# A change to a kernel

A Trainium2 kernel in raw Bass. Each change is traced through the code before it is run; then its result is given, and at the end why.

## The inputs

From the reference program:

~~~python
D_MODEL = 2048
BATCH = 1
SEQ = 512
DEPTH = 1
D_MIX = D_MODEL
SSM_WIDTH = D_MIX // 2
SSM_GROUP = 16
SSM_GROUPS = SSM_WIDTH // SSM_GROUP
SSM_STATE = 64
SSM_CHUNK = 128
DIFF_WIDTH = D_MIX // 4
DIFF_HEADS = 4
DIFF_HEAD_DIM = DIFF_WIDTH // (2 * DIFF_HEADS)
DIFF_V_DIM = 2 * DIFF_HEAD_DIM
XATTN_WIDTH = D_MIX - SSM_WIDTH - DIFF_WIDTH
XATTN_HEADS = 4
XATTN_HEAD_DIM = XATTN_WIDTH // XATTN_HEADS
MEM_TOKENS = 256
ROPE_THETA = 10000.0
Q_BLOCK = 128
NORM_EPS = 1e-6
MASK_VALUE = -1e30
_first_inputs = first_inputs
_narrow_inputs = first_inputs
DEPTH_2 = 2
CTX_LEN = 256
GRID_W = 64
D_MIX_2 = D_MODEL
HEAD_DIM = 128
ATTN_W = D_MIX_2 // 2
N_HEADS = ATTN_W // HEAD_DIM
N_KV_HEADS = 2
GQA_GROUP = N_HEADS // N_KV_HEADS
KV_W = N_KV_HEADS * HEAD_DIM
POOL_W = D_MIX_2 // 4
POOL_WINDOWS = (2, 4, 8, 16)
POOL_GROUPS = len(POOL_WINDOWS)
POOL_GC = POOL_W // POOL_GROUPS
FOURIER_W = D_MIX_2 - ATTN_W - POOL_W
FOURIER_GROUPS = 4
OFF_Q = 0
OFF_K = OFF_Q + ATTN_W
def setup_inputs(seed=0):
    out = dict(first_inputs(seed))
    for name, value in second_inputs(seed + 1).items():
        if name != "x":
            out[name + "_2"] = value
    return out
def setup_inputs(seed=0):
    import zlib
    import numpy as np
    out = dict(_drawn_inputs(seed))
    spreads = {}
    factors = {'b_glu': 4.925,
     'c_2': 8.0,
     'ctx_2': 8.0,
     'c_ctx_2': 8.0,
     'ada_w_2': 8.0,
     'ada_b_2': 53.067,
     'norm_g_2': 8.0,
     'w_in_2': 8.0,
     'q_norm_g_2': 64.0,
     'k_norm_g_2': 64.0,
     'pool_w_2': 8.0,
     'pool_scale_2': 8.0,
     'fourier_w_2': 8.0,
     'w_out_2': 8.0,
     'final_norm_g_2': 7.946}
    for name, (base, spread) in spreads.items():
        noise = np.random.default_rng([zlib.crc32(name.encode()), seed]).standard_normal(out[name].shape)
        drawn = base * np.exp(spread * noise) if base else spread * noise
        out[name] = __import__('jax').numpy.asarray(drawn.astype(out[name].dtype))
    for name, factor in factors.items():
        out[name] = (out[name] * factor).astype(out[name].dtype)
    return out
~~~

## The kernel

This version passes the check below. Parts that the changes do not touch are left out, as marked.

~~~python
import math
from contextlib import ExitStack
import numpy as np
import concourse.bass as bass
from concourse import mybir
F32 = mybir.dt.float32
F32R = mybir.dt.float32r
I32 = mybir.dt.int32
ALU = mybir.AluOpType
ACT = mybir.ActivationFunctionType
AX = mybir.AxisListType
P = 128
D = 2048
KC = D // P
T = 512
CT = 256
# ... lines 17 to 19 left out
IN2 = 4608 // P
SSM_TILES = 32
SSM_CH = 8
# ... lines 23 to 28 left out
COLS = {}
# ... lines 30 to 39 left out
        self.h, self.base = handle, CREDIT
    def at(self, n):
        return self.base + n
class Steps:
    def __init__(self, eng, count):
        self.eng, self.count = eng, count
# ... lines 46 to 71 left out
        self.count.base = self.n
def first(i):
    return isinstance(i, int) and i == 0
def row(ap, n):
    if isinstance(n, int):
        return ap[n]
    return ap[bass.ds(n, 1)].rearrange("a p n -> (a p) n")
def program(nc, cp, const, rope2, cn_sn, cs, invcnt, pos, x_in, mem_in, ctx_in, w_in, w_mem, w_glu,
            w_out, w_in2, w_out2, ada_w, ssm_b, ssm_c, pool_w, four_w, out):
    ctx = ExitStack()
    with ctx:
# ... lines 83 to 85 left out
        def count(name):
            counts.append(Count(ctx.enter_context(nc.semaphore(name))))
            return counts[-1]
# ... lines 89 to 92 left out
        w_hi = sb("w_hi", [P, 2, D], F32R)
        w_lo = sb("w_lo", [P, 2, D], F32R)
        raw = sb("raw", [P, 4, D])
# ... lines 96 to 126 left out
        raw_full = [count(f"raw_full{i}") for i in range(4)]
        hi_done, lo_done = count("hi_done"), count("lo_done")
        w_used = count("w_used")
# ... lines 130 to 150 left out
             "four_done", "pooled", "pool_done", "p_tanh", "f_tanh", "pool_out", "four_out", "resid_in", "resid_out",
             "mixd_in", "mixd_hi", "mixd_lo"))
# ... lines 153 to 158 stand in the diff
            "v_copied", "res_done", "res_hi", "res_lo", "gate_tanh"))
        row_out = [count(f"row_out{i}") for i in range(4)]
# ... lines 161 to 166 left out
        half_used, half_hi, half_lo, quarter_lo = (count(n) for n in ("half_used", "half_hi", "half_lo", "quarter_lo"))
        row_sums, sums_read, inverted = count("row_sums"), count("sums_read"), count("inverted")
# ... lines 169 to 175 stand in the diff
            stage_w = sum(b - a for a, b in segs)
            off = [sum(b - a for a, b in segs[:q]) for q in range(len(segs))]
            def accs(par):
                return [bank(2 * par + q)[:, 0:b - a] for q, (a, b) in enumerate(segs)]
            def stage(par):
                return xw[:, stage_at + par * stage_w:stage_at + (par + 1) * stage_w]
            def loop(st, body, lag=False):
                if side:
# ... lines 184 to 187 left out
            def rest(st, work):
                for n in range(nslot, nslot + side.extra):
                    work(st, n)
            with nc.Block() as block:
                @block.sync
                def _(sp):
                    def body(i):
                        for j in range(4):
                            n = 4 * i + j
                            sp.wait_ge(hi_done.h, hi_done.at(n - 3))
                            sp.wait_ge(lo_done.h, lo_done.at(n - 3))
                            if not (primed and first(i)):
                                sp.dma_start(raw[:, j, 0:size], wslot(n)).then_inc(raw_full[j].h, 16)
# ... lines 201 to 211 left out
                    for j in range(4 if then else 0):
                        sp.wait_ge(hi_done.h, hi_done.at(nslot - 3 + j))
                        sp.wait_ge(lo_done.h, lo_done.at(nslot - 3 + j))
                        sp.dma_start(raw[:, j, :], then(j)).then_inc(raw_full[j].h, 16)
# ... lines 216 to 225 left out
                    if side:
                        rest(sp, side.sync)
                @block.scalar
                def _(act):
                    st = Steps(act, va)
                    def read_out(n, par):
                        for e in blocks:
                            b = n * per_slot + e
                            act.wait_ge(w_used.h, w_used.at(b + 1))
                            if act_out:
                                act_out(st, b, accs((par * per_slot + e) % 2))
                            else:
                                act.wait_ge(stored[par].h, stored[par].at(4 * (n - par) if not isinstance(n, int) else 16 * (n // 4)))
                                for q, a in enumerate(accs(par % 2)):
                                    s = stage(par)[:, off[q]:off[q] + segs[q][1] - segs[q][0]]
                                    ins = act.activation(s, a, ACT.Copy)
                                ins.then_inc(staged.h, 1)
# ... lines 243 to 251 stand in the diff
                                side.scalar(act, n)
                    loop(st, body)
                    if ahead:
                        act.wait_ge(raw_full[0].h, raw_full[0].at(16 * (iters + 1)))
                        act.wait_ge(w_used.h, w_used.at(nslot - 1))
                        act.activation(w_hi[:, 0, :], raw[:, 0, :], ACT.Copy).then_inc(hi_done.h, 1)
                    if act_out or store:
                        read_out(nslot - 1, 3)
                    if side:
                        rest(act, side.scalar)
                    st.end()
                @block.vector
                def _(dve):
                    st = Steps(dve, vv)
                    def read_out(n, par):
                        for e in blocks:
                            vec_out(st, n * per_slot + e, accs((par * per_slot + e) % 2))
# ... lines 269 to 277 stand in the diff
                                side.vector(st, n)
                    loop(st, body, lag=True)
                    if ahead:
                        dve.wait_ge(hi_done.h, hi_done.at(nslot + 1))
                        dve.tensor_tensor(w_lo[:, 0, :], raw[:, 0, :], w_hi[:, 0, :].bitcast(F32), ALU.subtract).then_inc(lo_done.h, 1)
                    if vec_out:
                        read_out(nslot - 1, 3)
                    if side:
                        rest(st, side.vector)
                    st.end()
                if side:
                    @block.gpsimd
                    def _(pool):
                        side.gpsimd(pool)
                @block.tensor
                def _(pe):
                    def body(i):
                        for j in range(4):
                            n = 4 * i + j
                            pe.wait_ge(lo_done.h, lo_done.at(n + 1))
                            for e in blocks:
# ... lines 299 to 306 left out
                                for k in range(nk):
                                    wh = w_hi[:, j % 2, (e * nk + k) * P:(e * nk + k + 1) * P]
                                    wl = w_lo[:, j % 2, (e * nk + k) * P:(e * nk + k + 1) * P]
                                    for q, (lo, hi) in enumerate(segs):
# ... lines 311 to 313 left out
                                ins.then_inc(w_used.h, 1)
                            if side:
                                side.tensor(pe, n)
                    loop(Steps(pe, vp), body)
            for r in raw_full:
                r.base += 16 * iters
            hi_done.base += nslot
            lo_done.base += nslot
            w_used.base += nslot * per_slot
# ... lines 323 to 325 left out
                    s.base += 16 * iters
            elif vec_out:
# ... lines 328 to 336 stand in the diff
            x_k = [xw[:, k * T:(k + 1) * T] for k in range(KC)]
            mem_k = [xw[:, KC * T + k * CT:KC * T + (k + 1) * CT] for k in range(KC)]
            e_sb = xw[:, n_st * 160:n_st * (160 + 2 * (S_FINE + S_TURNS))].rearrange("p (t c n) -> p t c n", t=n_st, c=2)
            rms, rms_m = wide[:, 0:T], wide[:, T:T + CT]
            side = raw[:, 2:4, :].rearrange("p a n -> p (a n)")
            names = ("dt", "lrdt", "th", "k", "r", "r2", "s", "c", "are", "aim", "den", "nr", "t1", "t2", "zr", "zi",
                     "nzi", "wr", "wi", "wr2", "wi2", "mask")
            v = {name: side[:, q * n_st:(q + 1) * n_st] for q, name in enumerate(names)}
            v["zr"], v["zi"], v["nzi"] = z_at
            big = [side[:, 704 + q * 512:1216 + q * 512] for q in range(2)]
            sq = [side[:, D + q * T:D + (q + 1) * T] for q in range(4)]
            sqm = [side[:, D + q * CT:D + (q + 1) * CT] for q in range(4)]
            stg = [side[:, D + 1024 + q * T:D + 1024 + (q + 1) * T] for q in range(2)]
# ... lines 350 to 360 left out
            with nc.Block() as block:
                @block.sync
                def _(sp):
# ... lines 364 to 366 left out
                    for n in range(2):
                        sp.dma_start(raw[:, n, :], w_in[n]).then_inc(raw_full[n].h, 16)
# ... lines 369 to 373 left out
                    for n in range(2, tiles + 2):
                        sp.wait_ge(hi_done.h, hi_done.at(n - 1))
                        sp.wait_ge(lo_done.h, lo_done.at(n - 1))
                        if n < tiles:
                            sp.dma_start(raw[:, n % 2, :], w_in[n]).then_inc(raw_full[n % 2].h, 16)
                        else:
                            sp.dma_start(raw[:, n % 2, :], then(n % 2)).then_inc(raw_full[n % 2].h, 16)
# ... lines 381 to 387 left out
                        if n == 7:
# ... lines 389 to 393 left out
                            sp.dma_start(raw[:, 2, :], then(2)).then_inc(raw_full[2].h, 16)
# ... lines 395 to 401 left out
                def _(act):
                    credit(act, 0)
                    act.wait_ge(m1.h, m1.at(16))
                    c0 = COLS["cond"]
                    act.activation(ccol[:].rearrange("p k s -> p (k s)"), cv[:, c0:c0 + 32], ACT.Tanh, scale=0.5).then_inc(m4.h, 1)
# ... lines 407 to 416 left out
                    def high(n):
                        act.wait_ge(raw_full[n % 2].h, raw_full[n % 2].at(16 * (n // 2 + 1)))
                        if n == 2:
                            act.wait_ge(half_used.h, half_used.at(1))
                            act.activation(w_hi[:, 0, 0:D // 2], raw[:, 0, 0:D // 2], ACT.Copy).then_inc(half_hi.h, 1)
                            act.wait_ge(w_used.h, w_used.at(1))
# ... lines 423 to 476 left out
                def _(dve):
# ... lines 478 to 602 left out
                    c0 = COLS["cond"]
# ... lines 604 to 701 left out
        def ssm_and_conditions(then):
            slots, chunks = SSM_TILES, SSM_CH
# ... lines 704 to 725 left out
            with nc.Block() as block:
                @block.sync
                def _(sp):
# ... lines 729 to 771 left out
                    for q in range(2):
                        sp.wait_ge(stored[q].h, stored[q].at(16 * slots // 2))
# ... lines 774 to 811 left out
                def _(act):
                    def out_(n):
                        act.wait_ge(w_used.h, w_used.at(n + 1))
                        act.wait_ge(stored[n % 2].h, stored[n % 2].at(16 * (n // 2)))
                        act.activation(stg[n % 2], acc, ACT.Copy).then_inc(staged.h, 1)
                    def y_copy(c):
                        act.wait_ge(pair_used.h, pair_used.at(2 * c + 2))
                        act.wait_ge(stored[2].h, stored[2].at(16 * c))
                        act.activation(yst, y_ps, ACT.Copy).then_inc(y_out.h, 1)
                    def ada_copy(z):
                        act.wait_ge(ada_used.h, ada_used.at(KC * (z + 1)))
                        act.wait_ge(ada_turned.h, ada_turned.at(z))
                        act.activation(ada_sb, ada_ps[z % 2], ACT.Copy).then_inc(ada_copied.h, 1)
                    def table(n):
# ... lines 826 to 829 left out
                        for s in range(4):
# ... lines 831 to 838 left out
                            act.activation(gt[0][:, 0:m], er, ACT.Copy, scale=w_re)
                            act.activation(gt[1][:, 0:m], ei, ACT.Copy, scale=w_im)
                            act.activation(gt[2][:, 0:m], er, ACT.Copy, scale=w_im)
                            act.activation(gt[3][:, 0:m], ei, ACT.Copy, scale=w_re).then_inc(turn_in.h, 1)
                    for n in range(slots):
                        i, j = divmod(n, 4)
                        act.wait_ge(raw_full[0].h, raw_full[0].at(16 * (n + 1)))
                        act.wait_ge(w_used.h, w_used.at(n - 1))
                        act.activation(w_hi[:, n % 2, :], raw[:, 0, :], ACT.Copy).then_inc(hi_done.h, 1)
# ... lines 848 to 851 left out
                            y_copy(i - 1)
# ... lines 853 to 858 stand in the diff
                def _(dve):
# ... lines 860 to 879 left out
                    for n in range(slots):
                        i, j = divmod(n, 4)
                        dve.wait_ge(hi_done.h, hi_done.at(n + 1))
                        dve.tensor_tensor(w_lo[:, n % 2, :], raw[:, 0, :], w_hi[:, n % 2, :].bitcast(F32),
                                          ALU.subtract).then_inc(lo_done.h, 1)
# ... lines 885 to 910 left out
                        dve.wait_ge(st.sem, st.now)
# ... lines 912 to 917 stand in the diff
                @block.tensor
                def _(pe):
# ... lines 920 to 935 left out
                    for n in range(slots):
# ... lines 937 to 947 left out
                        for r in range(per):
                            m = per * n + r
                            z, k = m // KC, m % KC
                            pe.wait_ge(raw_full[1 + r].h, raw_full[1 + r].at(16 * (n + 1)))
# ... lines 952 to 959 left out
                        pe.wait_ge(lo_done.h, lo_done.at(n + 1))
# ... lines 961 to 967 left out
                        ins.then_inc(w_used.h, 1)
# ... lines 969 to 1045 left out
        def glu():
# ... lines 1047 to 1058 left out
            with nc.Block() as block:
# ... lines 1060 to 1098 left out
                def _(act):
                    def split(n):
# ... lines 1101 to 1107 stand in the diff
                        act.wait_ge(w_used.h, w_used.at(b + 1))
                        act.wait_ge(m2.h, m2.at(b - 1))
                        act.activation(sg[b % 2], bank(b % 2), ACT.Tanh, scale=0.5, bias=col("b_glu", b)).then_inc(m1.h, 1)
                        act.wait_ge(m2.h, m2.at(b + 1))
                        act.activation(h_hi[:, b, 0:T], sg[b % 2], ACT.Copy, scale=0.125).then_inc(m3.h, 1)
                        if b in (3, 4):
                            l = b - 3
                            act.wait_ge(chan_done.h, chan_done.at(l + 1))
                            act.wait_ge(lo_done.h, lo_done.at(1))
                            for z in range(2):
                                ins = act.activation(fm[l][:, :, z, :], bank(2 + 2 * l + z).rearrange("p (g d) -> p g d", g=4), ACT.Copy)
# ... lines 1119 to 1124 left out
                def _(dve):
                    st = Steps(dve, vv)
                    def split(n):
# ... lines 1128 to 1134 stand in the diff
                        dve.wait_ge(m1.h, m1.at(b + 1))
                        s_ = sg[b % 2]
# ... lines 1137 to 1143 left out
                def _(pe):
                    for b in range(8):
                        n = b // 2
                        pe.wait_ge(lo_done.h, lo_done.at(n + 1))
                        pe.wait_ge(m1.h, m1.at(b - 1))
                        for k in range(8):
                            o = (b % 2) * 1024 + k * P
                            wh, wl = w_hi[:, n % 2, o:o + P], w_lo[:, n % 2, o:o + P]
# ... lines 1152 to 1154 left out
                        ins.then_inc(w_used.h, 1)
# ... lines 1156 to 1175 left out
        def layer_attention(l, then):
# ... lines 1177 to 1197 left out
            with nc.Block() as block:
                @block.sync
                def _(sp):
                    for i in range(HEADS2):
# ... lines 1202 to 1213 left out
                            sp.wait_ge(res_lo.h, res_lo.at(pairs * (i - 1)))
                        sp.dma_start(g_sb[i % 2][:, 0:width], proj2[28 + i][:, 0:width]).then_inc(loaded[5 + i % 2].h, 16)
# ... lines 1216 to 1222 stand in the diff
                        i, q0, k0, nk = of(g)
                        kv = i // group
# ... lines 1225 to 1247 left out
                    def weighted(pr):
# ... lines 1249 to 1251 left out
                        pe.wait_ge(res_done.h, res_done.at(pr - 1))
# ... lines 1253 to 1271 left out
                def _(pool):
# ... lines 1273 to 1276 left out
                    def low(pr):
                        i, q0, k0, nk = of(2 * pr)
                        pool.wait_ge(res_hi.h, res_hi.at(pr + 1))
# ... lines 1280 to 1289 left out
                def _(act):
# ... lines 1291 to 1296 left out
                    def v_out(kv):
                        act.wait_ge(m3.h, m3.at(kv + 1))
                        act.wait_ge(o_ready.h, o_ready.at(kv * group * pairs))
                        act.activation(v_sb, t_ps[:, 0:W].rearrange("p (c d) -> p c d", d=P), ACT.Copy).then_inc(v_copied.h, 1)
# ... lines 1301 to 1370 left out
        def middle_attention(then):
            H = 4
            D_UNITS, UNITS = 4 * H, 8 * H
            def at(n):
                return xw[:, n * T:(n + 1) * T]
# ... lines 1376 to 1404 left out
            with nc.Block() as block:
# ... lines 1406 to 1535 left out
                def _(pool):
# ... lines 1537 to 1560 left out
                    def low_mem(pr):
                        j, c0 = pr // 2, (pr % 2) * CT
                        pool.wait_ge(res_hi.h, res_hi.at(pr + 1))
# ... lines 1564 to 1577 left out
                def _(act):
# ... lines 1579 to 1590 left out
                    def v_out(i):
                        n = T if i < H else CT
                        act.wait_ge(m3.h, m3.at(i + 1))
                        act.wait_ge(o_ready.h, o_ready.at(4 * (i - 1) if i <= H else D_UNITS + 2 * (i - 1 - H)))
                        act.activation(v_sb[i % 2][:, 0:n], x_ps[:, 0:n], ACT.Copy).then_inc(v_copied.h, 1)
# ... lines 1596 to 1604 left out
                    def read_out(g):
                        pr, o = (g - D_UNITS) // 2, (g % 2) * P
                        act.wait_ge(t_ready.h, t_ready.at(g + 1))
                        act.wait_ge(o_ready.h, o_ready.at(D_UNITS + pr - 1))
                        act.activation(wt[pr % 2].rearrange("p (c n) -> p c n", c=2)[:, :, o:o + P],
                                       t_ps[:, 0:CT].rearrange("p (c n) -> p c n", c=2), ACT.Copy).then_inc(t_out.h, 1)
                    def high_diff(j):
                        act.wait_ge(d_done.h, d_done.at(j + 1))
                        act.activation(h_hi[:, 8 + j, 0:T], gate[j], ACT.Copy).then_inc(mixd_hi.h, 1)
                    def high_mem(pr):
                        j, c0 = pr // 2, (pr % 2) * CT
                        act.wait_ge(res_done.h, res_done.at(pr + 1))
                        act.activation(h_hi[:, 12 + j, c0:c0 + CT], gate[H + j][:, c0:c0 + CT], ACT.Copy).then_inc(res_hi.h, 1)
# ... lines 1618 to 1621 left out
                    for g in range(UNITS):
# ... lines 1623 to 1627 left out
                        if 0 < g <= D_UNITS:
                            square(g - 1)
                        if g == D_UNITS:
# ... lines 1631 to 1637 left out
                            gate_tanh_of(i)
                        if g - 1 in back:
# ... lines 1640 to 1645 stand in the diff
                    st = Steps(dve, vv)
                    def rope(i, z):
# ... lines 1648 to 1665 left out
                    def weights(g):
# ... lines 1667 to 1695 left out
                    def result_mem(pr):
                        j, c0 = pr // 2, (pr % 2) * CT
                        dve.wait_ge(o_ready.h, o_ready.at(D_UNITS + pr + 1))
                        dve.wait_ge(silu_done.h, silu_done.at(H + j + 1))
                        x = gate[H + j][:, c0:c0 + CT]
                        dve.scalar_tensor_tensor(x, o_ps[pr % 2][:, 0:CT], 0.5, x, ALU.mult, ALU.mult).then_inc(res_done.h, 1)
# ... lines 1702 to 1712 left out
                    for g in range(UNITS):
# ... lines 1714 to 1722 left out
                        if 0 < g <= D_UNITS:
                            rows(g - 1)
                        if g == D_UNITS:
                            first_inv = inv[:, :, 0]
                            dve.wait_ge(sq_done.h, sq_done.at(D_UNITS))
# ... lines 1728 to 1730 left out
                        if g == D_UNITS + 1:
# ... lines 1732 to 1738 left out
                            silu(i)
                        if g in back:
# ... lines 1741 to 1746 stand in the diff
                         (loaded[5], 32), (loaded[6], 32), (gate_in[0], 32), (gate_in[1], 32), (gate_in[2], 32), (gate_in[3], 32),
                         (rot_done, 2 * H), (roped, 2 * H), (q_done, 4 * H), (s_ready, UNITS), (neg_max, UNITS),
# ... lines 1749 to 1755 stand in the diff
        def context_high(act, k, src, l):
            act.wait_ge(ctx_scaled.h, ctx_scaled.at(k + 1))
# ... lines 1758 to 1762 left out
        class ContextPrepare:
# ... lines 1764 to 1805 left out
            def end(self):
                for c in (ctx_sq, ctx_added, ctx_scaled, ctx_hi, ctx_low):
# ... lines 1808 to 1814 stand in the diff
                    (lambda a, b: xk[:, n, a:b])
            def act_out(st, n, accs):
# ... lines 1817 to 1819 left out
            def vec_out(st, n, accs):
                dve = st.eng
                dve.wait_ge(w_used.h, w_used.at(n + 1))
                if gate_layer is not None and isinstance(n, int):
                    dve.wait_ge(resid_in.h, resid_in.at(64))
                for q, (a, b) in enumerate(segs):
                    x = xrow(n)(a, b)
                    if gate_layer is None:
                        ins = dve.tensor_copy(x, accs[q])
                    else:
                        if isinstance(n, int):
                            g = mods[:, gate_layer, 32 + n, q:q + 1]
                        else:
                            g = mods[:].rearrange("p l k s -> p (l k s)")[:, bass.ds(n * 2 + gate_layer * 96 + 64 + q, 1)]
# ... lines 1834 to 1849 left out
            def reload(sp):
                for q in range(4):
                    sp.dma_start(xk[:, 4 * q:4 * q + 4, :], resid[4 * q:4 * q + 4].rearrange("k p n -> p k n")).then_inc(resid_in.h, 16)
            def load_context(sp):
                for q in range(4):
# ... lines 1855 to 1861 stand in the diff
            if keeps:
                resid_out.base += 16 * KC
            if gate_layer is None:
# ... lines 1865 to 1871 stand in the diff
                parts = [(1, 4, lat, "ctx"), (1, 8, both, None), (3, 12, lat, "qk"), (3, 24, lat, "mix")]
            else:
                width = W
                parts = [(2, 4, both, None), (3, 12, both, "qk"), (3, 24, both, "mix")]
# ... lines 1876 to 1879 left out
            late = 16 if l == 0 else 0
# ... lines 1881 to 1928 left out
            with nc.Block() as block:
                @block.sync
                def _(sp):
                    st = Steps(sp, vp)
                    if l == 0:
                        for q in range(2):
                            sp.wait_ge(hi_done.h, hi_done.at(q + 1))
                            sp.wait_ge(lo_done.h, lo_done.at(q + 1))
                            sp.dma_start(raw[:, q, :].rearrange("p (k n) -> p k n", k=4), x_in[:, 8 + 4 * q:12 + 4 * q, :]
                                         ).then_inc(raw_full[q].h, 16)
                        for q in range(4):
                            sp.wait_ge(m1.h, m1.at(4 * q + 4))
                            sp.dma_start(resid[4 * q:4 * q + 4].rearrange("k p n -> p k n"), xk[:, 4 * q:4 * q + 4, :]).then_inc(row_out[q].h, 16)
                            if q < 2:
                                sp.dma_start(raw[:, 2 + q, :], w_in2[2 + q]).then_inc(raw_full[2 + q].h, 16)
# ... lines 1944 to 1947 left out
                    for iters, n0, segs, kind in parts:
                        def body(i):
                            for j in range(4):
                                n = n0 + 4 * i + j
                                sp.wait_ge(hi_done.h, hi_done.at(n - 3))
                                sp.wait_ge(lo_done.h, lo_done.at(n - 3))
                                sp.dma_start(raw[:, j, :], row(w_in2, n + l * IN2)).then_inc(raw_full[j].h, 16)
                                w_ = (before if first(i) and j < 2 else segs)[-1][1]
                                sp.wait_ge(staged.h, staged.at(n - 1))
                                sp.dma_start(row(proj2, n - 2)[:, 0:w_], stage[j % 2][:, 0:w_]).then_inc(stored[j % 2].h, 16)
# ... lines 1958 to 1961 left out
                        def qk_turn(i, j, s):
# ... lines 1963 to 1968 left out
                            sp.dma_start(q_sb[j], row(proj2, s)).then_inc(q_in[j].h, 16)
                            if not (first(i) and j < 3):
                                sp.wait_ge(q_done.h, q_done.at(s - 2))
                                sp.dma_start(row(proj2, s - 3), q_sb[(j + 1) % 4]).then_inc(q_out[(j + 1) % 4].h, 16)
# ... lines 1973 to 1995 left out
                        def mix_turn(c):
# ... lines 1997 to 1999 left out
                            if c == 8:
# ... lines 2001 to 2006 stand in the diff
                                    sp.dma_start(where[:, 0:w_], proj2[r][:, 0:w_]).then_inc(loaded[q].h, 16)
# ... lines 2008 to 2037 left out
                def _(act):
                    st = Steps(act, va)
                    def read_out(n, par, segs_):
                        act.wait_ge(w_used.h, w_used.at(n + 1))
# ... lines 2042 to 2047 left out
                    act.wait_ge(raw_full[1].h, raw_full[1].at(16))
                    act.activation(w_hi[:, 1, :], raw[:, 1, :], ACT.Copy).then_inc(hi_done.h, 1)
# ... lines 2050 to 2061 left out
                    for k in range(KC):
                        x = xk[:, k, 0:T]
                        act.wait_ge(scaled.h, scaled.at(k + 1))
                        if low_on_pool(k):
                            act.activation(x, x, ACT.Identity, bias=shift_at(k)).then_inc(shifted.h, 1)
                            act.wait_ge(shifted.h, shifted.at(k // 2 + 1))
                            act.activation(h_hi[:, k, 0:T], x, ACT.Copy).then_inc(hi_ready.h, 1)
                        else:
                            act.activation(h_hi[:, k, 0:T], x, ACT.Identity, bias=shift_at(k)).then_inc(hi_ready.h, 1)
                    act.wait_ge(raw_full[2].h, raw_full[2].at(16 + late))
                    act.wait_ge(half_used.h, half_used.at(1))
                    act.activation(w_hi[:, 0, 0:D // 2], raw[:, 2, 0:D // 2], ACT.Copy).then_inc(half_hi.h, 1)
                    act.wait_ge(w_used.h, w_used.at(1))
                    act.activation(w_hi[:, 0, D // 2:D], raw[:, 2, D // 2:D], ACT.Copy).then_inc(hi_done.h, 1)
                    read_out(0, 0, head)
                    act.wait_ge(raw_full[3].h, raw_full[3].at(16 + late))
                    act.wait_ge(w_used.h, w_used.at(2))
                    act.activation(w_hi[:, 1, :], raw[:, 3, :], ACT.Copy).then_inc(hi_done.h, 1)
# ... lines 2080 to 2082 left out
                    for iters, n0, segs, kind in parts:
                        def body(i):
                            for j in range(4):
                                n = n0 + 4 * i + j
                                act.wait_ge(raw_full[j].h, raw_full[j].at(4 * (n - j) + 16 + late))
                                act.wait_ge(w_used.h, w_used.at(n - 1))
                                act.activation(w_hi[:, j % 2, :], raw[:, j, :], ACT.Copy).then_inc(hi_done.h, 1)
# ... lines 2090 to 2104 left out
                        def mix_turn(c):
                            if c < 0 or c > 8:
                                return
                            if c % 2:
# ... lines 2109 to 2111 left out
                                if both_w:
                                    act.activation(y[:, 10 * P:12 * P], bank(6)[:, CT:2 * CT], ACT.Copy)
                                act.activation(y[:, 0:T], psum[2][:, T:2 * T], ACT.Copy).then_inc(odd_copied.h, 1)
                            elif c:
# ... lines 2116 to 2119 left out
                                act.wait_ge(fgate_in.h, fgate_in.at(16 * (g + 1)))
                                act.wait_ge(four_st.h, four_st.at(16 * g))
# ... lines 2122 to 2127 stand in the diff
                def _(dve):
                    st = Steps(dve, vv)
# ... lines 2130 to 2157 left out
                    dve.wait_ge(hi_done.h, hi_done.at(3))
                    dve.tensor_tensor(w_lo[:, 0, D // 2:D], raw[:, 2, D // 2:D], w_hi[:, 0, D // 2:D].bitcast(F32),
                                      ALU.subtract).then_inc(lo_done.h, 1)
                    dve.wait_ge(hi_done.h, hi_done.at(4))
                    dve.tensor_tensor(w_lo[:, 1, :], raw[:, 3, :], w_hi[:, 1, :].bitcast(F32), ALU.subtract).then_inc(lo_done.h, 1)
# ... lines 2163 to 2166 left out
                    def gate_out(n):
                        par, w_ = n % 2, parts[-1][2]
                        dve.wait_ge(gate_tanh.h, gate_tanh.at(n - gates + 1))
                        for q, (a_, (a, b)) in enumerate(zip(accs(par, w_), w_)):
                            t_ = stage[par][:, a:b]
                            ins = dve.scalar_tensor_tensor(t_, t_, 1.0, a_, ALU.add, ALU.mult)
                            ins.then_inc(staged.h if q == len(w_) - 1 else st.step(), 1)
                    for iters, n0, segs, kind in parts:
                        def body(i):
                            for j in range(4):
                                n = n0 + 4 * i + j
                                dve.wait_ge(hi_done.h, hi_done.at(n + 1))
                                dve.tensor_tensor(w_lo[:, j % 2, :], raw[:, j, :], w_hi[:, j % 2, :].bitcast(F32),
                                                  ALU.subtract).then_inc(lo_done.h, 1)
# ... lines 2181 to 2231 left out
                        def mix_turn(c):
# ... lines 2233 to 2272 left out
                            else:
# ... lines 2274 to 2288 left out
                                                             ALU.mult, ALU.mult).then_inc(st.step(), 1)
                                th_ = f_th[:, 0:T].rearrange("p (a r) -> p a r", r=4)
# ... lines 2291 to 2296 stand in the diff
                @block.gpsimd
                def _(pool):
                    pool.wait_ge(hi_done.h, hi_done.at(2))
                    pool.tensor_tensor(w_lo[:, 1, :], raw[:, 1, :], w_hi[:, 1, :].bitcast(F32), ALU.subtract).then_inc(lo_done.h, 1)
                    if l == 0:
                        for k in range(KC):
                            x = xk[:, k, 0:T]
                            slot = (2, 3, 0, 1)[k // 4]
                            pool.wait_ge(raw_full[slot].h, raw_full[slot].at(16 if slot > 1 else 32))
# ... lines 2306 to 2312 left out
                def _(pe):
                    st = Steps(pe, vp)
                    def context(n, k):
                        acc = bank(2 * n + 1)[:, 0:CT]
                        wh, wl = w_hi[:, n, k * P:(k + 1) * P], w_lo[:, n, k * P:(k + 1) * P]
                        if k == 0:
                            pe.wait_ge(lo_done.h, lo_done.at(n + 1))
# ... lines 2320 to 2322 left out
                    def latent(n, k):
                        acc = bank(2 * n)
                        wh, wl = w_hi[:, n, k * P:(k + 1) * P], w_lo[:, n, k * P:(k + 1) * P]
                        if k == 0:
                            pe.wait_ge(lo_done.h, lo_done.at(n + 1))
# ... lines 2328 to 2335 left out
                        if k == KC - 1:
                            ins.then_inc(w_used.h, 1)
# ... lines 2338 to 2360 left out
                    for n in range(2, head_tiles):
                        a_ = accs(n % 2, head)
                        pe.wait_ge(staged.h, staged.at(n - 1))
                        for k in range(KC):
                            if n == 2 and k == 0:
                                pe.wait_ge(half_lo.h, half_lo.at(1))
                            elif k == 0 or (n == 2 and k == KC // 2):
                                pe.wait_ge(lo_done.h, lo_done.at(n + 1))
# ... lines 2369 to 2373 left out
                        ins.then_inc(w_used.h, 1)
                    for iters, n0, segs, kind in parts:
                        def body(i):
                            for j in range(4):
                                n = n0 + 4 * i + j
                                a_ = accs(j % 2, segs)
                                pe.wait_ge(lo_done.h, lo_done.at(n + 1))
# ... lines 2381 to 2488 left out
        opening(lambda n: w_in[8] if n == 0 else ada_w[0, 0](n - 1))
# ... lines 2490 to 2510 stand in the diff
def _blocks(w):
# ... lines 2512 to 2616 left out
~~~

## The check

Each version is built for the chip and then run in the instruction-level simulator with its race detector on. The run must end, and the outputs must be finite and agree with the reference within bounds. A version can fail by a data race, a semaphore race, a deadlock, NaN or inf, wrong values, a read of memory that it has not written, or a refusal by the build. The simulator fills memory that was never written with NaN and refuses most reads of bytes that still belong to an earlier tile.

## Change 1, to the kernel above

~~~diff
--- before.py
+++ after.py
@@ -153,6 +153,7 @@
         low_ready, low_ready_v = count("low_ready"), count("low_ready_v")
         mask_in, roped, norms, factors, o_scaled, turned_back, d_done, gate_mult = (count(n) for n in (
             "mask_in", "roped", "norms", "factors", "o_scaled", "turned_back", "d_done", "gate_mult"))
+        first_hi = count("first_hi")
         gate_in = [count(f"gate_in{i}") for i in range(4)]
         odd_copied, shifted = count("odd_copied"), count("shifted")
         v_copied, res_done, res_hi, res_lo, gate_tanh = (count(n) for n in (
@@ -169,7 +170,7 @@
         m1, m2, m3, m4, m5, m6 = (count(f"stage{i}") for i in range(1, 7))
         def linear(iters, wslot, nk, h0, segs, per_slot=1, store=None, act_out=None, vec_out=None,
                    stage_at=0, beside=None, keep=None, primed=False,
-                   side=None, then=None, ahead=False):
+                   side=None, then=None, ahead=False, begun=False):
             nslot = 4 * iters
             size = per_slot * nk * P
             blocks = [count_ for count_ in range(per_slot)]
@@ -243,9 +244,10 @@
                     def body(i):
                         for j in range(4):
                             n = 4 * i + j
-                            act.wait_ge(raw_full[j].h, raw_full[j].at(16 * (i + 1)))
-                            act.wait_ge(w_used.h, w_used.at((n - 1) * per_slot))
-                            act.activation(w_hi[:, j % 2, 0:size], raw[:, j, 0:size], ACT.Copy).then_inc(hi_done.h, 1)
+                            if not (begun and first(i) and j == 0):
+                                act.wait_ge(raw_full[j].h, raw_full[j].at(16 * (i + 1)))
+                                act.wait_ge(w_used.h, w_used.at((n - 1) * per_slot))
+                                act.activation(w_hi[:, j % 2, 0:size], raw[:, j, 0:size], ACT.Copy).then_inc(hi_done.h, 1)
                             if (act_out or store) and not (first(i) and j == 0):
                                 read_out(n - 1, (j - 1) % 4)
                             if side:
@@ -269,9 +271,10 @@
                     def body(i):
                         for j in range(4):
                             n = 4 * i + j
-                            dve.wait_ge(hi_done.h, hi_done.at(n + 1))
-                            dve.tensor_tensor(w_lo[:, j % 2, 0:size], raw[:, j, 0:size],
-                                              w_hi[:, j % 2, 0:size].bitcast(F32), ALU.subtract).then_inc(lo_done.h, 1)
+                            if not (begun and first(i) and j == 0):
+                                dve.wait_ge(hi_done.h, hi_done.at(n + 1))
+                                dve.tensor_tensor(w_lo[:, j % 2, 0:size], raw[:, j, 0:size],
+                                                  w_hi[:, j % 2, 0:size].bitcast(F32), ALU.subtract).then_inc(lo_done.h, 1)
                             if vec_out and not (first(i) and j == 0):
                                 read_out(n - 1, (j - 1) % 4)
                             if side:
@@ -328,9 +331,6 @@
                 acc_free_v.base += nslot * per_slot
             else:
                 acc_free.base += nslot * per_slot
-        def prime(sp, wslot):
-            for n in range(4):
-                sp.dma_start(raw[:, n, :], wslot(n)).then_inc(raw_full[n].h, 16)
         z_at = [wide[:, 4 * T + q * SSM_TILES:4 * T + (q + 1) * SSM_TILES] for q in range(3)]
         def opening(then):
             n_st, tiles = SSM_TILES, 8
@@ -853,6 +853,9 @@
                         if n:
                             out_(n - 1)
                     ada_copy(3 * LAYERS - 1)
+                    act.wait_ge(raw_full[0].h, raw_full[0].at(16 * (slots + 1)))
+                    act.wait_ge(w_used.h, w_used.at(slots - 1))
+                    act.activation(w_hi[:, 0, :], raw[:, 0, :], ACT.Copy).then_inc(hi_done.h, 1)
                     out_(slots - 1)
                     y_copy(chunks - 1)
                 @block.vector
@@ -912,6 +915,8 @@
                         dve.wait_ge(x_ready.h, x_ready.at(n + 1))
                         if n - 1 in full_at:
                             conditions(full_at.index(n - 1))
+                    dve.wait_ge(hi_done.h, hi_done.at(slots + 1))
+                    dve.tensor_tensor(w_lo[:, 0, :], raw[:, 0, :], w_hi[:, 0, :].bitcast(F32), ALU.subtract).then_inc(lo_done.h, 1)
                     conditions(3 * LAYERS - 1)
                     dve.wait_ge(st.sem, st.now)
                     st.end()
@@ -1101,7 +1106,6 @@
                         act.wait_ge(raw_full[n].h, raw_full[n].at(16))
                         act.wait_ge(w_used.h, w_used.at(2 * (n - 1)))
                         act.activation(w_hi[:, n % 2, :], raw[:, n, :], ACT.Copy).then_inc(hi_done.h, 1)
-                    split(0)
                     for b in range(8):
                         if b % 2 == 0 and b < 6:
                             split(b // 2 + 1)
@@ -1128,7 +1132,6 @@
                         dve.wait_ge(hi_done.h, hi_done.at(n + 1))
                         dve.tensor_tensor(w_lo[:, n % 2, :], raw[:, n, :], w_hi[:, n % 2, :].bitcast(F32),
                                           ALU.subtract).then_inc(lo_done.h, 1)
-                    split(0)
                     for b in range(8):
                         if b % 2 == 0 and b < 6:
                             split(b // 2 + 1)
@@ -1216,7 +1219,8 @@
                         sp.wait_ge(mixd_lo.h, mixd_lo.at(i))
                         sp.dma_start(mix_sb[:, 0:width], mixd[i][:, 0:width]).then_inc(mixd_in.h, 16)
                         if i == 0:
-                            prime(sp, then)
+                            for n in range(1, 4):
+                                sp.dma_start(raw[:, n, :], then(n)).then_inc(raw_full[n].h, 16)
                 @block.tensor
                 def _(pe):
                     def scores(g):
@@ -1640,6 +1644,10 @@
                             high_diff(back[g - 1])
                         if g > D_UNITS + 2 and b % 2:
                             high_mem((g - D_UNITS - 3) // 2)
+                        if g in (D_UNITS + 8, D_UNITS + 10):
+                            c0 = (g - D_UNITS - 8) * T
+                            act.wait_ge(raw_full[0].h, raw_full[0].at(16))
+                            act.activation(w_hi[:, 0, c0:c0 + 2 * T], raw[:, 0, c0:c0 + 2 * T], ACT.Copy).then_inc(first_hi.h, 1)
                     high_mem(2 * H - 1)
                 @block.vector
                 def _(dve):
@@ -1741,6 +1749,13 @@
                             result_diff(back[g])
                         if g > D_UNITS + 2 and b % 2:
                             result_mem((g - D_UNITS - 3) // 2)
+                        if D_UNITS + 10 <= g < D_UNITS + 14:
+                            q = g - D_UNITS - 10
+                            w_ = slice(q * T, (q + 1) * T)
+                            dve.wait_ge(first_hi.h, first_hi.at(q // 2 + 1))
+                            ins = dve.tensor_tensor(w_lo[:, 0, w_], raw[:, 0, w_], w_hi[:, 0, w_].bitcast(F32), ALU.subtract)
+                            if q == 3:
+                                ins.then_inc(lo_done.h, 1)
                     result_mem(2 * H - 1)
                     st.end()
             for s, v in ((mask_in, 16), (loaded[0], 16 * H), (loaded[1], 16 * H), (loaded[2], 32 * H), (loaded[3], 32), (loaded[4], 32),
@@ -1749,7 +1764,7 @@
                          (exp_done, exps(UNITS)), (p_ready, UNITS), (t_ready, UNITS), (t_out, UNITS), (m3, 2 * H), (v_copied, 2 * H),
                          (o_ready, D_UNITS + 2 * H), (o_read, D_UNITS), (sq_done, D_UNITS), (norms, 1), (root_done, 1), (factors, 1),
                          (o_scaled, H), (turned_back, H), (d_done, H), (tanh_g, 2 * H), (silu_done, 2 * H), (gate_mult, H), (mixd_hi, H),
-                         (res_done, 2 * H), (res_hi, 2 * H)):
+                         (res_done, 2 * H), (res_hi, 2 * H), (first_hi, 2)):
                 s.base += v
         def context_scaled(dve, k, dst, rstd_c, l):
             dve.scalar_tensor_tensor(dst, xk[:, k, T:W], mods[:, l, 16 + k, 1:2], rstd_c, ALU.mult, ALU.mult).then_inc(ctx_scaled.h, 1)
@@ -1808,7 +1823,7 @@
                     c.base += KC
                 ctx_sum.base += 1
                 ctx_root.base += 1
-        def out_projection(weights, base, segs, gate_layer, then=None, side=None):
+        def out_projection(weights, base, segs, gate_layer, then=None, side=None, begun=False):
             a0, a1 = segs[0][0], segs[-1][1]
             def xrow(n):
                 return (lambda a, b: xw[:, bass.ds(n * W + a, b - a)]) if not isinstance(n, int) else \
@@ -1855,7 +1870,7 @@
                     sp.dma_start(xk[:, 4 * q:4 * q + 4, T:W], ctx_in[:, 4 * q:4 * q + 4, :]).then_inc(loaded[4].h, 16)
             keeps = gate_layer is not None and gate_layer < LAYERS - 1
             linear(4, lambda n: row(weights, n + base), KC, 0, segs, act_out=act_out, vec_out=vec_out,
-                   beside=load_context if gate_layer is None else reload, primed=True, then=then, ahead=then is not None, side=side,
+                   beside=load_context if gate_layer is None else reload, primed=True, begun=begun, then=then, ahead=then is not None, side=side,
                    keep=(lambda n: (row(resid, n), xrow(n)(0, W))) if keeps else None)
             if gate_layer is not None:
                 resid_in.base += 64
@@ -1865,7 +1880,7 @@
                 loaded[4].base += 64
             for s, v in ((sq_ready, KC), (sq_summed, KC - 1), (sum_ready, KC)):
                 s.base += v
-        def projections(l):
+        def projections(l, then):
             both, lat = [(0, T), (T, W)], [(0, T)]
             if l == LAYERS - 1:
                 width = T
@@ -2001,6 +2016,9 @@
                                 load_pool_gate(3)
                                 return
                             if c == 9:
+                                sp.wait_ge(hi_done.h, hi_done.at(IN2 - 3))
+                                sp.wait_ge(lo_done.h, lo_done.at(IN2 - 3))
+                                sp.dma_start(raw[:, 0, :], then(0)).then_inc(raw_full[0].h, 16)
                                 store_mixed(3)
                                 for q, r, where in ((0, 0, q_next), (2, 8, k_next), (4, 10, v_next)):
                                     w_ = width if q == 0 else W
@@ -2122,6 +2140,9 @@
                                 act.activation(f_th[:, 0:width], f_gate[:, 0:width], ACT.Tanh, scale=0.5).then_inc(f_tanh.h, 1)
                         turns(st, iters, body, kind)
                         before = segs
+                    act.wait_ge(raw_full[0].h, raw_full[0].at(4 * IN2 + 16 + late))
+                    act.wait_ge(w_used.h, w_used.at(IN2 - 1))
+                    act.activation(w_hi[:, 0, :], raw[:, 0, :], ACT.Copy).then_inc(hi_done.h, 1)
                     read_out(IN2 - 1, (IN2 - 1) % 2, before)
                     st.end()
                 @block.vector
@@ -2291,6 +2312,8 @@
                                 dve.scalar_tensor_tensor(th_, f_lat.rearrange("p (r a) -> p a r", r=4), f_scale[0], th_,
                                                          ALU.mult, ALU.mult).then_inc(st.tell(four_out, g + 1), 1)
                         turns(st, iters, body, kind, 5 if kind == "qk" else 0)
+                    dve.wait_ge(hi_done.h, hi_done.at(IN2 + 1))
+                    dve.tensor_tensor(w_lo[:, 0, :], raw[:, 0, :], w_hi[:, 0, :].bitcast(F32), ALU.subtract).then_inc(lo_done.h, 1)
                     gate_out(IN2 - 1)
                     dve.wait_ge(st.sem, st.now)
                     st.end()
@@ -2490,21 +2513,21 @@
         ssm_and_conditions(lambda n: row(w_mem, n))
         prep = GluPrepare()
         linear(2, lambda n: row(w_mem, n), KC, 0, [(T, W)], store=lambda n: row(mkv, n), primed=True, side=prep,
-               then=lambda n: w_glu[n])
+               begun=True, ahead=True, then=lambda n: w_glu[n])
         prep.end()
         glu()
         middle_attention(lambda n: row(w_out, n))
         ctx_side = ContextPrepare()
         def first_layer(j):
             return row(w_in2, j) if j < 2 else x_in[:, 4 * (j - 2):4 * (j - 1), :].rearrange("p k n -> p (k n)")
-        out_projection(w_out, 0, [(0, T)], None, then=first_layer, side=ctx_side)
+        out_projection(w_out, 0, [(0, T)], None, begun=True, then=first_layer, side=ctx_side)
         ctx_side.end()
         both = [(0, T), (T, W)]
         for l in range(LAYERS):
             last = l == LAYERS - 1
-            projections(l)
+            projections(l, lambda n: row(w_out2, n + 16 * l))
             layer_attention(l, lambda n: row(w_out2, n + 16 * l))
-            out_projection(w_out2, 16 * l, [(0, T)] if last else both, l, then=None if last else lambda n: row(w_in2, n + IN2))
+            out_projection(w_out2, 16 * l, [(0, T)] if last else both, l, begun=True, then=None if last else lambda n: row(w_in2, n + IN2))
         final_norm()
 def _cols(a, n):
     return np.asarray(a, np.float32).reshape(n, P).T
~~~

### Trace

1. Hunks in order.
 - New semaphore count `first_hi`.
 - `linear` gains `begun`. Scalar skips its waits, its copy into `w_hi[:, 0]` and its `hi_done` increment for slot 0. Vector skips slot 0's `hi_done` wait, its subtract into `w_lo[:, 0]` and its `lo_done` increment.
 - `prime` is deleted.
 - ssm tail: scalar copies `raw[:, 0, :]` to `w_hi[:, 0, :]` (`hi_done` +1), and vector makes `w_lo[:, 0, :]` (`lo_done` +1).
 - `glu`: `split(0)` goes on scalar and vector.
 - `layer_attention`: sync loads raw slots 1 to 3 only.
 - `middle_attention`: scalar copies two 1024-column halves at `g` = D_UNITS+8 and +10 (`first_hi`). Vector subtracts four 512-column quarters at +10 to +13 (`lo_done` on the last). `first_hi` base += 2.
 - `out_projection` passes `begun`. `projections` gains `then`, a load of `raw[:, 0]` at c == 9, and a high and a low split at the tails.
 - Call sites: `begun=True` for the `w_mem`, `w_out` and `w_out2` products, plus `ahead=True` for `w_mem`.

2. The contract of `begun`. The end of `linear` has `hi_done.base += nslot` and `lo_done.base += nslot`, so each stage must supply nslot increments of both relative to its base, one of them from the stage before when `begun`. `ahead` adds one more for the following stage. Each of the three callers therefore needs one early `hi_done` and one early `lo_done`.

3. ssm feeding `w_mem`. With slots = 32, scalar waits `raw_full[0].at(16 * 33)` and `w_used.at(31)`. Slot 30 was the last in `w_hi[:, 0]`, and slot 31 sits in `w_hi[:, 1]`, so PE has finished with the half being overwritten. `hi_done` reaches 33, vector waits for 33 and then gives `lo_done` 33. The `then` loads are in left-out lines. The `w_mem` product starts with both counts one ahead, so this contract is met.

4. `w_mem` feeding `glu`. With nslot = 8, scalar's `ahead` waits `raw_full[0].at(48)` and `w_used.at(7)`, then gives `hi_done` 9 through skipped slot 0 (1), slots 1 to 7 (7) and ahead (1). Vector waits 9 and gives `lo_done` 9. In `glu`, `split(0)` carried `raw_full[0].at(16)`, `w_used.at(-2)` and the `hi_done.at(1)` wait. Its work is now done earlier, and `split(1)` still waits `hi_done.at(2)`, which scalar raises. The removed pieces are replaced one for one.

5. `projections` feeding `w_out2`. IN2 = 4608 // 128 = 36. The last raw slot 0 use is n = 32, whose copy makes `hi_done` 33, and sync waits `at(33)` on both counts before reloading. For n = 32 the `raw_full` wait is 4*32+16 = 144 (+late), so the added 4*36+16 = 160 (+late) is one DMA more. `w_used.at(35)` covers n = 34, the last tile in `w_hi[:, 0]`. Scalar raises `hi_done` to 37; vector waits 37 and raises `lo_done`. `layer_attention` then loads raw 1 to 3, the three slots still missing. Whether it uses `w_hi[:, 0]`, `w_lo[:, 0]` or `raw[:, 0]` as scratch is in left-out lines.

6. `middle_attention` feeding `w_out`, data side. T = 512. At D_UNITS+8, c0 = 0 and columns 0 to 1023 are copied; at D_UNITS+10, c0 = 1024 and columns 1024 to 2047 are copied. Quarters q = 0 to 3 wait `first_hi.at(1)`, 1, 2, 2, so each subtract follows its copy. UNITS = 32 and D_UNITS = 16, so g reaches 31 and includes 24, 26 and 26 to 29. All four quarters are issued. The single `lo_done` sits on q = 3; the Trainium skill's VectorE page says a held instruction waits and its PSUM page says the VectorE queue is strict FIFO, and earlier quarters on that engine write disjoint columns. The data are complete.

7. The same stage, semaphore side. Does anything raise `hi_done` here? The scalar copies end in `.then_inc(first_hi.h, 1)` both times, and the vector one raises only `lo_done`. No added line raises `hi_done`. Could an unseen line do so? Before the change `out_projection` itself supplied all 16, plus one ahead, with waits such as vector's `hi_done.at(n + 1)`. The passing kernel had no spare increment to borrow, and the diff shows every altered line. So `hi_done` enters the `w_out` product at base+0 rather than base+1, while `lo_done` enters at base+1.

8. Run of the `w_out` product (iters 4, nslot 16, `ahead` since `then=first_layer`).
 - n = 0: both engines skip. PE waits `lo_done.at(1)`, already true, and raises `w_used` to 1.
 - n = 1: scalar copies and makes `hi_done` 1. Vector wants `hi_done.at(2)` and waits.
 - n = 2: scalar wants `w_used.at(1)`, satisfied; its copy makes `hi_done` 2, which releases vector's slot 1. That is late but harmless.
 - n = 8: scalar's copy makes `hi_done` 8, releasing vector's n = 7, which wants 8. Each vector step lags one scalar copy, and scalar's `w_used.at(n - 1)` needs only low parts up to slot n-2, so this part advances.
 - n = 15: scalar makes 15. Vector n = 15 wants 16.

9. The tail. Sync's `then` loads want `hi_done.at(13)` to `at(16)`; the j = 0 load passes. Scalar's ahead step wants `raw_full[0].at(80)` and `w_used.at(15)`, both reachable, and makes `hi_done` 16. Vector finishes n = 15 and then meets `dve.wait_ge(hi_done.h, hi_done.at(nslot + 1))`, which is 17. Scalar's remaining lines are `read_out` and the side work; neither printed part raises `hi_done`. Vector stops ahead of its last `read_out(nslot - 1, 3)`.

10. Could a later stage release it? If scalar could run on into `projections`, its slot 1 copy would supply the 17th. The shortage would still be carried forward. The last `out_projection` has `then=None`, so no ahead copy follows; its 16 increments (one early, 15 inside) again leave the count one short of vector's `hi_done.at(16)` at n = 15. Nothing later raises it. On either reading a wait is never met.

11. Is a race met first? In the `w_out` product every shortage of `hi_done` makes a wait stricter, and `lo_done` is exact, so sync still reloads a raw slot only after its subtract. Scratch uses of `w_hi[:, 0]` in the attention stages remain unprinted and do not support a finding.

12. Weighing. Three of the four handovers into a skipped slot 0 keep `hi_done` and `lo_done` in step. The one from `middle_attention` raises only `lo_done`, on every schedule. The forecast is a hang of the vector engine, expected at `hi_done.at(17)` in the `w_out` product.

Verdict before the run: it deadlocks (chance of passing: 4 in 100).

### Result

The version deadlocked.

~~~text
DeadlockException: Deadlock detected!
simulate(): machine quiescent with 9 timeline(s) still parked — deadlock:
  Core 0: DVE waits for ACT, ACT waits for DVE.
  The program has branches, so an instruction said to be still to come may never run.
  Core 0: DVE is stuck at I-9618 (TensorTensor, kernel.py:276): hi_done (Sem116) is 57 and must be >= 58. ACT I-9430 (Activation, kernel.py:250) would add 1, but comes 3 instructions after I-9426, where ACT is stuck; 93 more instructions would add to it.
  Core 0: ACT is stuck at I-9426 (EventSemaphore, just before kernel.py:1834): sq_ready (Sem125) is 36 and must be >= 37. DVE I-9622 (TensorScalarPtr, kernel.py:1856) would add 1, but comes 2 instructions after I-9618, where DVE is stuck; 47 more instructions would add to it.
  Core 0: PE is stuck at I-9927 (EventSemaphore, just before kernel.py:314): lo_done (Sem117) is 57 and must be >= 58. PL I-12079 (TensorTensor, kernel.py:2323) would add 1, but comes 36 instructions after I-9828, where PL is stuck; 94 more instructions would add to it.
  Core 0: SP is stuck at I-9375 (EventSemaphore, just before kernel.py:201): hi_done (Sem116) is 57 and must be >= 58. ACT I-9430 (Activation, kernel.py:250) would add 1, but comes 3 instructions after I-9426, where ACT is stuck; 93 more instructions would add to it.
  Core 0: PL is stuck at I-9828 (TensorCopy, kernel.p
~~~

## Trying a fix

Step 7 found this fault. `DVE` needs `hi_done` 58 but has 57; `PE` shows `lo_done` already 57. The message is cut at `PL`. A repair can supply one `hi_done` in `middle_attention`, once both halves are copied; the second copy is that place.

~~~diff
--- before.py
+++ after.py
@@ -1648,5 +1648,6 @@
                             c0 = (g - D_UNITS - 8) * T
                             act.wait_ge(raw_full[0].h, raw_full[0].at(16))
-                            act.activation(w_hi[:, 0, c0:c0 + 2 * T], raw[:, 0, c0:c0 + 2 * T], ACT.Copy).then_inc(first_hi.h, 1)
+                            high = first_hi if g == D_UNITS + 8 else hi_done
+                            act.activation(w_hi[:, 0, c0:c0 + 2 * T], raw[:, 0, c0:c0 + 2 * T], ACT.Copy).then_inc(high.h, 1)
                     high_mem(2 * H - 1)
                 @block.vector
@@ -1753,5 +1754,6 @@
                             q = g - D_UNITS - 10
                             w_ = slice(q * T, (q + 1) * T)
-                            dve.wait_ge(first_hi.h, first_hi.at(q // 2 + 1))
+                            high = first_hi if q < 2 else hi_done
+                            dve.wait_ge(high.h, high.at(1))
                             ins = dve.tensor_tensor(w_lo[:, 0, w_], raw[:, 0, w_], w_hi[:, 0, w_].bitcast(F32), ALU.subtract)
                             if q == 3:
@@ -1765,5 +1767,5 @@
                          (o_ready, D_UNITS + 2 * H), (o_read, D_UNITS), (sq_done, D_UNITS), (norms, 1), (root_done, 1), (factors, 1),
                          (o_scaled, H), (turned_back, H), (d_done, H), (tanh_g, 2 * H), (silu_done, 2 * H), (gate_mult, H), (mixd_hi, H),
-                         (res_done, 2 * H), (res_hi, 2 * H), (first_hi, 2)):
+                         (res_done, 2 * H), (res_hi, 2 * H), (first_hi, 1)):
                 s.base += v
         def context_scaled(dve, k, dst, rstd_c, l):
~~~

The second copy raises `hi_done` to base+1, so slot 1 brings base+2 and releases the vector engine. Quarters 2 and 3 wait for that increment, and `first_hi` now rises by 1, matching its base. `linear` already adds 16 to `hi_done.base`, so no further total changes. The remaining risk is a second fault behind the hang, such as scratch use of `w_hi[:, 0]` in left-out attention lines; it looks modest. Chance of passing: 87 in 100.

The patched version passed the check.

The run confirms the missing increment; its passing shows no scratch clash either, though the patched version was not run on a chip. The patch cures the fault: quarters 2 and 3 still wait for the same second copy, under the name `hi_done`, so no order is added and no overlap or part of the change is given up. The try's "once both halves are copied" is too strict: the first copy could carry the increment instead, untested, since quarter 3's `lo_done` follows both copies.

## Why change 1 failed

The rule that decides the case is that a wait ends only if its count can be reached by increments that do not themselves depend on that wait; it comes from the code and the message. Before the change slot 0's own scalar copy inside `linear` raised `hi_done`, and the later waits of the product count that increment. The Trainium skill's page on debugging hangs lists unsatisfiable semaphore waits as a cause, so a chip would stop too (not run).

The trace in hindsight. Step 7 decided it: no line raised `hi_done`. The verdict and the cause are right, the place wrong.

Step 8 is false: "its copy makes `hi_done` 2, which releases vector's slot 1. That is late but harmless". Slot 2's copy comes after `read_out(0, 0)`, where scalar waits on `sq_ready` 37; that wait needs a vector instruction behind the stuck subtract, so `hi_done` stays at base+1, which is 57. The later trips of step 8 ("so this part advances") and the run of step 9 are not reached: sync stops at slot 5, before any `then` load, so "the j = 0 load passes", "makes `hi_done` 16" and "Vector finishes n = 15" are false of this run.

Step 12's place is false: "expected at `hi_done.at(17)`"; the message gives 58 over base 56, `at(2)`.

Step 8 rested on `act_out` and part of `vec_out`, which are left out, without saying so. Step 6 leaned on the held-instruction rule, which its order does not need; what it uses is the vector engine's in-order queue. The scratch doubts of steps 5 and 11 are settled for the simulator by the patched version, which passed.

To carry over. When a consumer's first step is moved into the preceding stage, check that the early code raises every semaphore the skipped code raised, by as much, or that the waits and bases are changed to match; then walk the consumer's first slots with its read-outs included to see where the shortage bites.
